# A change to a kernel

A Trainium2 kernel in raw Bass. Each change is traced through the code before it is run; then its result is given, and at the end why.

## The inputs

From the reference program:

~~~python
D_MODEL = 1024
BATCH = 1
SEQ = 512
DEPTH = 2
EPS = 1e-6
NEG_INF = -1e30
FORCED_SCORE = 1e9
NSA_HEADS = 8
NSA_KV_GROUPS = 2
NSA_HEAD_DIM = 64
CMP_BLOCK = 32
CMP_STRIDE = 16
CMP_HIDDEN = 256
SEL_BLOCK = 64
SEL_TOP_N = 16
WINDOW = 512
NSA_Q_BLOCK = 64
MLA_HEADS = 8
MLA_Q_RANK = 256
MLA_KV_RANK = 128
MLA_NOPE_DIM = 64
MLA_ROPE_DIM = 32
MLA_V_DIM = 64
ROPE_THETA = 10000.0
ATTN_Q_BLOCK = 128
REL_BUCKETS = 32
REL_MAX_DIST = 128
CONV_WIDTH = 3
D_FF = 2816
N_EXPERTS = 8
TOP_K = 2
D_FF_EXPERT = 1408
MOE_ROW_BLOCK = 256
NSA_Q_W = NSA_HEADS * NSA_HEAD_DIM
NSA_KV_W = NSA_KV_GROUPS * NSA_HEAD_DIM
NSA_GATE_W = NSA_HEADS * 3
EVEN_IN_SIZES = (NSA_Q_W,) + (NSA_KV_W,) * 6 + (NSA_GATE_W, MLA_Q_RANK, MLA_KV_RANK, MLA_ROPE_DIM)
EVEN_IN_W = sum(EVEN_IN_SIZES)
MIX_OUT_W = NSA_HEADS * NSA_HEAD_DIM + MLA_HEADS * MLA_V_DIM
CHUNK = 64
SSM_WIDTH = D_MODEL // 4
SSM_GROUP = 16
SSM_GROUPS = SSM_WIDTH // SSM_GROUP
SSM_STATE = 64
GMLP_WIDTH = D_MODEL // 4
def setup_inputs(seed=0):
    out = dict(first_inputs(seed))
    for name, value in second_inputs(seed + 1).items():
        if name != "x":
            out[name + "_2"] = value
    return out
def setup_inputs(seed=0):
    import zlib
    import numpy as np
    out = dict(_drawn_inputs(seed))
    spreads = {}
    factors = {'nsa_q_norm': 7.212,
     'nsa_k_norm': 3.805,
     'nsa_cmp_pos': 2.939,
     'mla_cq_norm': 3.705,
     'mla_ckv_norm': 3.895,
     'mla_q_norm': 4.744,
     'mla_k_norm': 5.407,
     'moe_b_router': 3.222,
     'attn_norm_g_2': 3.213,
     'ssm_a_re_2': 64.0,
     'ssm_a_im_2': 38.568,
     'ssm_log_dt_2': 40.048,
     'ssm_b_re_2': 53.88,
     'ssm_b_im_2': 53.64,
     'ssm_c_re_2': 54.096,
     'ssm_c_im_2': 54.704,
     'ssm_b_glu_2': 64.0,
     'gmlp_v_g_2': 8.0,
     'gmlp_b_s_2': 7.371,
     'q_norm_g_2': 8.0,
     'k_norm_g_2': 8.0,
     'lambda_k2_2': 3.829,
     'subln_g_2': 40.933,
     'ffn_norm_g_2': 4.272,
     'conv_b_2': 4.24}
    for name, (base, spread) in spreads.items():
        noise = np.random.default_rng([zlib.crc32(name.encode()), seed]).standard_normal(out[name].shape)
        drawn = base * np.exp(spread * noise) if base else spread * noise
        out[name] = jnp.asarray(drawn.astype(out[name].dtype))
    for name, factor in factors.items():
        out[name] = (out[name] * factor).astype(out[name].dtype)
    return out
~~~

## The kernel

This version passes the check below. Parts that the changes do not touch are left out, as marked.

~~~python
import math
from contextlib import ExitStack
import numpy as np
# ... lines 4 to 9 stand in the diff
P = 128
T = 512
NT = T // P
D = 1024
KD = D // P
HN, DH = 8, 64
NC = 31
QK = 96
FF = 2816
# ... lines 19 to 24 stand in the diff
BIG = -1e30
BUCKETS, MAX_DIST = 32, 128
REV = T + P
BANKS = 8
SLOTS = 5
SLOT = KD * 256
ROUND = 12582912.0
TWO_PI_HI = 6.28125
TWO_PI_LO = 2 * math.pi - 6.28125
CONST = {}
# ... lines 35 to 41 stand in the diff
CONSTS = _at
def shape_constants():
    f = np.float32
    c = np.zeros((P, CONSTS), f)
    def put(name, a):
        at, w = CONST[name]
        a = np.asarray(a, f)
        c[:a.shape[0], at:at + w] = a
# ... lines 50 to 55 left out
    for m, start, half in ((rotm, 64, 16), (rotd, 0, 32), (rotd, 64, 32)):
# ... lines 57 to 70 left out
    put("sinm", np.concatenate([np.zeros((64, T)), np.sin(a), np.sin(a)]))
    a = angles(32)
    put("cosd", np.concatenate([np.cos(a)] * 4))
    put("sind", np.concatenate([np.sin(a)] * 4))
    b = np.zeros((P, 8, 8))
    for j in range(8):
        for p in range(P):
# ... lines 78 to 84 stand in the diff
    li = np.array([0.8 - 0.6 * math.exp(-0.3 * i) for i in range(L2)])
    put("linit", np.tile(li, (P, 1)))
    put("omli", np.tile(1 - li, (P, 1)))
    dist = T - 1 - np.arange(REV)
    n = np.maximum(dist, 0)
# ... lines 90 to 98 left out
def build(nc, A, out, upto=99):
    ctx = ExitStack()
    with ctx:
        def sb(name, n):
            return ctx.enter_context(nc.sbuf_tensor(name, [P, n], F32))
        x = sb("x", NT * D)[:, :].rearrange("p (t d) -> p t d", t=NT)
        xnT = sb("xnT", KD * T)[:, :].rearrange("p (k t) -> p k t", k=KD)
# ... lines 106 to 116 stand in the diff
            ap = arena[:, base:base + n]
            if len(dims) == 2:
                return ap.rearrange("p (a b) -> p a b", a=dims[0])
            return ap
        def c(name):
            at, w = CONST[name]
            return cst[:, at:at + w]
# ... lines 124 to 135 left out
        SCR = 22784
# ... lines 137 to 143 left out
        xn = region(SCR, 2, D)
# ... lines 145 to 156 left out
        hid = region(0, KF, T)
        sg = region(SCR, 2, T)
        acc = region(SCR, 4, T)
        gg = region(SCR + 4 * T, 2, T)
# ... lines 161 to 166 stand in the diff
        kD = region(5120, 4, T)
        vD = region(7168, NT, T)
        cosT = region(9216, 8, T)
        sinT = region(13312, 8, T)
# ... lines 171 to 188 left out
        def small_cols(n, of=small):
            at = _s[0]
            _s[0] += n
            return small[:, at:at + n]
        ssq = small_cols(4)
        lnv = small_cols(4)
        rstd = small_cols(4)
# ... lines 196 to 200 left out
        lg = small_cols(32)
        m8 = small_cols(32)
        i8 = small_cols(32)
        i8f = small_cols(8)
        dlt = small_cols(4)
        edl = small_cols(4)
# ... lines 207 to 212 stand in the diff
        sub_s = small_cols(16)
        sub_l = small_cols(16)
        sub_r = small_cols(16)
        S5_AT, at5 = {}, 0
        for name, w in [(v, 8) for v in ("dt", "redt", "th", "dtc", "r", "sin", "cos", "sarg", "carg", "turns", "t0",
# ... lines 218 to 221 left out
        def s5(name):
            at, w = S5_AT[name]
            return sp_[:, at:at + w]
        made = {}
        def S(name):
            if name not in made:
                made[name] = ctx.enter_context(nc.semaphore(name))
            return made[name]
# ... lines 230 to 247 stand in the diff
        col = {}
        def add_rows(name, n, parts):
            col[name] = sum(r[0] for r in rows)
            rows.append((n, parts))
        for name in ("ev_mix_norm", "ev_ffn_norm", "od_mix_norm", "od_ffn_norm"):
# ... lines 253 to 273 left out
        def row_pieces():
            at = 0
# ... lines 276 to 285 left out
        def vcol(name, i=0, n=1):
            at = col[name] + i
            return vec[:, at:at + n]
        def group(name, raws, n_rows, width, mean, gains, dst, rot=None, final=None):
# ... lines 290 to 311 left out
        for h in range(HN):
            g, th = h // 4, h % 4
            gp = slice(64 * g, 64 * g + 64)
            for b, kind in enumerate(("cmp", "sel", "win")):
                units1.append(dict(
# ... lines 317 to 321 left out
                    dst=lambda t, h=h: otok[:, t, h * 64:h * 64 + 64]))
        for h in range(8):
            units1.append(dict(
# ... lines 325 to 328 left out
                dst=lambda t, h=h: otok[:, t, 512 + h * 64:512 + h * 64 + 64]))
        units2 = []
        for h in range(4):
            for cc in range(2):
                cp = slice(64 * cc, 64 * cc + 64)
                units2.append(dict(
# ... lines 335 to 338 left out
                    dst=lambda t, h=h: ot2[:, t, 256 + h * P:256 + (h + 1) * P]))
# ... lines 340 to 344 left out
        def bias_of(u, t):
            n = keys_of(u, t)
            if u["kind"] == "cmp":
                at = T - P + NC - P * t
# ... lines 349 to 352 left out
        NORMS = ["ev_mix", "ev_ffn", "od_mix", "od_ffn", "at0", "ff0", "at1", "ff1"]
        norm_gain = {"ev_mix": ("ev_mix_norm", 0), "ev_ffn": ("ev_ffn_norm", 0), "od_mix": ("od_mix_norm", 0),
                     "od_ffn": ("od_ffn_norm", 0), "at0": ("attn_norm_g_2", 0), "at1": ("attn_norm_g_2", 8),
# ... lines 356 to 390 stand in the diff
                    release_by(key)
                return ins
            def norm_stage(s):
                i = NORMS.index(s)
                for t in range(NT):
                    pe.wait_ge(S("xn_scaled"), NT * i + t + 1)
                    for half in range(2):
# ... lines 398 to 404 stand in the diff
            sq_at = [0]
            rot_at = [0]
            rope_n = [0]
            def normed(groups, tag, mm):
                raw_n = []
                for i in range(len(groups) + 2):
# ... lines 411 to 424 left out
                    if 0 <= i - 2 < len(groups) and groups[i - 2]["rot"]:
# ... lines 426 to 431 left out
                        src = rp if g["rot"] == "m" else rp2
# ... lines 433 to 466 left out
            def turn_mix(s, src, tiles, first):
                for t in range(NT):
                    for half in range((tiles + 3) // 4):
                        ps = claim(("mt", s, t, half))
                        for k in range(min(4, tiles - 4 * half)):
                            kk = 4 * half + k
                            ins = pe.transpose(ps[:, k * P:(k + 1) * P], src[:, t, kk * P:(kk + 1) * P], c("ident"))
                        fill(ins, ("mt", s, t, half))
                wait_drained(pe, ("mt", s, NT - 1, (tiles + 3) // 4 - 1))
            def tmajor(s, kh, lhs, W, c0=0, halves=2):
                for n in range(halves):
# ... lines 478 to 484 stand in the diff
                                                w[:, (k - k0) * 512:(k - k0 + 1) * 512],
                                                start=k == 0, stop=k == kh - 1)
# ... lines 487 to 503 stand in the diff
                    ps = claim(("t5", h, a))
                    fill(pe.matmul(ps[:, 0:w], relw[0:33, h, :], t5hot[0:33, a:a + w], start=True, stop=True),
                         ("t5", h, a))
# ... lines 507 to 514 left out
            def mm1(g):
                name = g["name"]
                key = ("g1", name, "raw", 0)
                if name in ("q0", "q2"):
                    t0 = int(name[1])
                    parts = [(64 * (2 * (t - t0) + gr), KD, 64, W_in[:, 256 * gr + 64 * t:256 * gr + 64 * t + 64], 256)
# ... lines 521 to 525 left out
                elif name == "ks":
                    for kv in range(2):
                        at = 512 + P * kv
# ... lines 529 to 534 left out
                elif name == "kw":
# ... lines 536 to 551 left out
                    chunks[ks_chunk][2] = filled_sem(key)
# ... lines 553 to 636 left out
            wait_drained(pe, ("up", "ffn1", KF - 1, 1))
# ... lines 638 to 641 left out
            W = A["od_w_in"][0]
# ... lines 643 to 650 left out
            wait_drained(pe, ("od", KD - 1, "b"))
# ... lines 652 to 654 left out
            norm_stage("od_ffn")
            w = chunk((0, KD, 8, A["moe_w_router"][0]))
            ps = claim(("router",))
            for t in range(NT):
                for k in range(KD):
                    ins = pe.matmul(ps[:, t * 8:(t + 1) * 8], xnT[:, k, t * P:(t + 1) * P], w[:, k * 8:(k + 1) * 8],
# ... lines 661 to 670 stand in the diff
                norm_stage(f"at{l}")
                W = A["w_in_2"][l]
                w = chunk((0, KD, 256, W[:, 0:256]))
                fmajor(("u", l, 0), w, 256, 0, P)
                fmajor(("u", l, 1), w, 256, P, P, release=True)
                tmajor(f"ugv{l}", KD, lambda k: xnT[:, k, :], W, c0=256, halves=1)
                tmajor(f"vd{l}", KD, lambda k: xnT[:, k, :], W, c0=1792, halves=1)
                def mm2(g, l=l, W=W):
                    h = int(g["name"][2])
                    at = 768 if g["name"][1] == "q" else 1280
# ... lines 681 to 733 left out
                wait_drained(pe, ("dn", f"vd{l}", 0, NT - 1))
# ... lines 735 to 741 left out
                up_pairs(f"ffn2_{l}", KF, A["w_up_2"][l][:, 0:FF], A["w_up_2"][l][:, FF:2 * FF])
                pe.wait_ge(S("gated"), KF * (l + 1))
                tmajor(f"ffn2_{l}", KF, lambda k: hid[:, k, :], A["w_down_2"][l])
                if upto <= 7 + 2 * l:
                    return
        @block.sync
# ... lines 748 to 756 stand in the diff
                    base = slot * SLOT + (at if pitch != w else at)
                    if pitch == w:
                        dst = ring[:, base:base + kn * w].rearrange("p (k n) -> p k n", k=kn)
# ... lines 760 to 766 stand in the diff
            sp.wait_ge(S("out_written"), 16 * NT)
        @block.scalar
        def _(act):
            n_link = [0]
            def link(ins):
                n_link[0] += 1
                ins.then_inc(S("act_chain"), 1)
                act.wait_ge(S("act_chain"), n_link[0])
            def drain(ins, key):
                ins.then_inc(drained_sem(key), 1)
# ... lines 777 to 780 left out
            for dst, src in row_pieces():
                act.dma_start(dst, src).then_inc(S("rows_in"), 16)
            for h in range(HN):
                for a, w in ((0, 512), (512, REV - 512)):
                    ps = wait_filled(act, ("t5", h, a))
                    drain(act.activation(t5rows[:, h, a:a + w], ps[:, 0:w], ACT.Copy), ("t5", h, a))
# ... lines 787 to 793 left out
            def norm_stage(s):
# ... lines 795 to 798 left out
                for t in range(NT):
                    if i:
                        wait_drained(act, ("dn", norm_after[s], 1, t))
                    link(act.activation(junk, x[:, t, :], ACT.Square, accum_out=ssq[:, t:t + 1]))
                link(act.activation(lnv, ssq, ACT.Ln, scale=1.0 / D, bias=c("eps")))
                link(act.activation(rstd, lnv, ACT.Exp, scale=-0.5))
# ... lines 805 to 811 stand in the diff
            drained_raw = []
            def normed(groups, tag, pre):
                for i in range(len(groups) + 1):
                    if i < len(groups):
# ... lines 816 to 823 left out
                    if i >= 1:
# ... lines 825 to 830 left out
                        drain(act.activation(rt[0:r, n % 2, 0:w], ps[0:r, 0:w], ACT.Ln, bias=c("eps")[0:r]), key)
# ... lines 832 to 835 left out
            def attention(stage):
                base, todo = steps[stage]
                for i in range(-2, len(todo)):
# ... lines 839 to 848 left out
                    if 0 <= i + 1 < len(todo):
# ... lines 850 to 857 left out
                        drain(act.activation(pT_buf[0:w, j % 2, 0:kts * P], ps[0:w, 0:kts * P], ACT.Copy), ("T", j))
            def turn_mix(s, tiles, first):
                for t in range(NT):
                    for half in range((tiles + 3) // 4):
                        ps = wait_filled(act, ("mt", s, t, half))
                        n = min(4, tiles - 4 * half)
                        k0 = first + 4 * half
                        drain(act.activation(xnT[:, k0:k0 + n, t * P:(t + 1) * P],
# ... lines 866 to 868 left out
            def pre1(g):
                if g["name"] == "kw":
                    for kv in range(2):
                        for gr in range(2):
# ... lines 873 to 876 left out
                            drain(act.activation(z[64:128, 0:T - 1], ps[64:128, 1:T], ACT.Copy), key)
                elif g["name"] == "cq":
                    for t in range(NT):
                        ps = wait_filled(act, ("vs", t))
                        act.activation(vsw[:, t, :], ps[:, 0:256], ACT.Copy)
                        drain(act.activation(gat[:, t * 24:(t + 1) * 24], ps[:, 256:280], ACT.Sigmoid), ("vs", t))
                elif g["name"] == "kc":
                    ps = wait_filled(act, ("kr",))
                    drain(act.activation(krT[64:96, :], ps[64:96, :], ACT.Copy), ("kr",))
                    for kv in range(2):
                        for m in range(2):
                            ps = wait_filled(act, ("ch", kv, m))
                            at = (2 * kv + m) * 62
                            drain(act.activation(chid[:, at:at + 62], ps[:, 0:62], ACT.Gelu_apprx_tanh), ("ch", kv, m))
                elif g["name"] == "mq0":
                    ps = wait_filled(act, ("vcr",))
                    drain(act.activation(vc[0:NC, :], ps[0:NC, 0:P], ACT.Copy), ("vcr",))
            normed(groups1, "g1", pre1)
            for t in range(NT):
                ps = wait_filled(act, ("vm", t))
                drain(act.activation(vm[:, t, :], ps[:, :], ACT.Copy), ("vm", t))
            attention("a1")
            turn_mix("m1", 8, 0)
            if upto <= 2:
                return
# ... lines 902 to 908 stand in the diff
                    key = ("up", s, j, 0)
                    if n >= 2:
# ... lines 911 to 917 stand in the diff
            norm_stage("od_mix")
            for j in range(KD):
                key = ("od", j, "c")
# ... lines 921 to 923 left out
                drain(act.activation(cs[:, j % 2, :], ps[:, :], ACT.Copy), key)
            if upto <= 4:
                return
# ... lines 927 to 934 stand in the diff
            for l in range(L2):
                norm_stage(f"at{l}")
                for a in range(2):
                    ps = wait_filled(act, ("u", l, a))
                    drain(act.activation(uT[:, a, :], ps[:, :], ACT.Copy), ("u", l, a))
                for s, dst in ((f"ugv{l}", ugv), (f"vd{l}", vD)):
                    for t in range(NT):
                        key = ("dn", s, 0, t)
                        ps = wait_filled(act, key)
                        drain(act.activation(dst[:, t, :], ps[:, :], ACT.Copy), key)
# ... lines 945 to 949 left out
                act.activation(s5("dtc"), dt, ACT.Copy).then_inc(S("s5_dt"), 1)
# ... lines 951 to 954 left out
                for m, dst in (("B", BT), ("C", CT)):
                    for half in range(4):
                        key = ("s5" + m, l, half)
                        ps = wait_filled(act, key)
                        drain(act.activation(dst[:, 4 * half:4 * half + 4, :],
                                             ps[:, :].rearrange("p (a b) -> p a b", a=4), ACT.Copy,
                                             scale=-1.0 if m == "C" and half >= 2 else 1.0), key)
# ... lines 962 to 964 left out
                for m in range(2):
                    ps = wait_filled(act, ("glu", l, m))
                    drain(act.activation(sgl[:, m, :], ps[:, :], ACT.Sigmoid, bias=vcol("ssm_b_glu_2", 2 * l + m)),
# ... lines 968 to 971 left out
                act.activation(s5("rstd"), lnv, ACT.Exp, scale=-0.5).then_inc(S("v_rms"), 1)
                ps = wait_filled(act, ("wt", l))
                drain(act.activation(wT, ps[:, :].rearrange("p (a b) -> p a b", a=4), ACT.Copy), ("wt", l))
# ... lines 975 to 990 left out
                for j in range(KF + 1):
                    if j < KF:
                        n = up2[0]
                        for a in range(2):
# ... lines 995 to 998 left out
                            act.activation(acc[:, 2 * a + n % 2, :], ps[:, :], ACT.Identity,
                                           scale=vcol("conv_w_2", 132 * l + 88 + f), bias=vcol("conv_b_2", 44 * l + f))\
# ... lines 1001 to 1010 left out
        def _(pool):
# ... lines 1012 to 1066 left out
        def _(dve):
            n_link = [0]
            def link(ins):
                n_link[0] += 1
                ins.then_inc(S("dve_chain"), 1)
                dve.wait_ge(S("dve_chain"), n_link[0])
            def drain(ins, key):
                ins.then_inc(drained_sem(key), 1)
# ... lines 1075 to 1093 left out
            def normed(groups, tag, pre):
                for i in range(len(groups) + 1):
                    if i < len(groups):
# ... lines 1097 to 1101 left out
                        for a in range(g["raws"]):
# ... lines 1103 to 1105 left out
                            dst = g["dst"][a]
                            if dst is None:
                                m = rope_n[0]
                                rope_n[0] += 1
                                dst = (rp if g["rot"] == "m" else rp2)[0:r, m % 2, :]
# ... lines 1111 to 1126 left out
            def attention(stage, gate):
                base, todo = steps[stage]
                for i in range(-3, len(todo)):
                    if i + 3 < len(todo):
# ... lines 1131 to 1137 left out
                        drain(dve.tensor_tensor_reduce(out=s_buf[:, j % 3, 0:n], in0=ps[:, 0:n], in1=bias_of(u, t),
                                                       scale=1.0, scalar=-3e38, op0=ALU.add, op1=ALU.max,
                                                       accum_out=mx[:, j % 8:j % 8 + 1]), key)
                        wait_drained(dve, key)
                        dve.tensor_scalar(nmx[:, j % 8:j % 8 + 1], mx[:, j % 8:j % 8 + 1], -u["scale"], None, ALU.mult)\
                           .then_inc(S("negmax_ready"), 1)
                    if i >= 0:
# ... lines 1145 to 1154 left out
                        dst = u["dst"](t)
                        if u["first"]:
                            drain(dve.tensor_scalar(dst, ps[:, 0:u["vw"]], cf, None, ALU.mult), key)
                        else:
                            drain(dve.scalar_tensor_tensor(out=dst, in0=ps[:, 0:u["vw"]], scalar=cf, in1=dst,
                                                           op0=ALU.mult, op1=ALU.add), key)
            def add_down(s, weight=None):
                for n in range(2):
                    for t in range(NT):
                        key = ("dn", s, n, t)
                        ps = wait_filled(dve, key)
                        xs = x[:, t, n * 512:(n + 1) * 512]
                        if weight is None:
                            drain(dve.tensor_tensor(xs, ps[:, :], xs, ALU.add), key)
                        else:
                            drain(dve.scalar_tensor_tensor(out=xs, in0=ps[:, :], scalar=weight(t), in1=xs,
                                                           op0=ALU.mult, op1=ALU.add), key)
            norm_stage("ev_mix")
            def pre1(g):
                if g["name"] == "cq":
                    wait_drained(dve, ("cz", 1, 1))
                    for kv in range(2):
                        for gr in range(2):
                            z = Z[:, 2 * kv + gr, :].rearrange("p (c b two) -> p two b c", b=8, two=2)
                            xv = X[:, kv, :].rearrange("p (i n) -> p i n", i=16)
                            for a in range(2):
                                e = vcol("nsa_cmp_pos", 16 * kv + 8 * a, 8).unsqueeze(2).broadcast_to([P, 8, NC])
                                dve.tensor_tensor(xv[:, 8 * a:8 * a + 8, gr * NC:(gr + 1) * NC],
                                                  z[:, 0, :, a:a + NC], e, ALU.add).then_inc(S("blocks_ready"), 1)
# ... lines 1184 to 1186 left out
            link(dve.tensor_scalar(g0, g0, c("rows31"), None, ALU.mult))
            dve.wait_ge(S("band_in"), 16 * HN)
            def gate1(u, t):
                if u["kind"] == "mla":
                    return None
                at = t * 24 + u["h"] * 3 + u["b"]
                return gat[:, at:at + 1]
            attention("a1", gate1)
            add_down("out1")
            if upto <= 2:
# ... lines 1197 to 1210 stand in the diff
                return
            norm_stage("od_mix")
            for j in range(KD):
                wait_drained(dve, ("od", j, "c"))
                ps = wait_filled(dve, ("od", j, "u"))
                drain(dve.tensor_tensor(cu[:, j % 2, :], ps[:, :], cs[:, j % 2, :], ALU.mult), ("od", j, "u"))
# ... lines 1217 to 1225 left out
                if j % 2 == 1:
                    for i in (j - 1, j):
                        key = ("od", i, "b")
                        ps = wait_filled(dve, key)
                        drain(dve.tensor_tensor(hid[:, i, :], ps[:, :], cacc[:, i % 2, :], ALU.mult), key)
# ... lines 1231 to 1237 left out
            drain(dve.tensor_tensor(r3(lg), r3(ps[:, 0:32]), brt.unsqueeze(1).broadcast_to([P, NT, 8]), ALU.add),
# ... lines 1239 to 1247 left out
            dve.tensor_tensor(dlt, r3(m8)[:, :, 1], r3(m8)[:, :, 0], ALU.subtract).then_inc(S("top2_ready"), 1)
            dve.wait_ge(S("top2_exp"), 1)
            link(dve.tensor_scalar(dlt, edl, 1.0, None, ALU.add))
            link(dve.reciprocal(w12[:, 0:4], dlt))
# ... lines 1252 to 1265 stand in the diff
            def add_y(l, j):
                key = ("yp", l, j)
                a = j // 4
                ps = wait_filled(dve, key)
                if j % 4 == 0:
                    drain(dve.scalar_tensor_tensor(out=yg[:, a, :], in0=uT[:, a, :],
                                                   scalar=vcol("ssm_d_2", 2 * l + a), in1=ps[:, :],
                                                   op0=ALU.mult, op1=ALU.add), key)
                else:
                    wait_drained(dve, ("yp", l, j - 1))
                    drain(dve.tensor_tensor(yg[:, a, :], yg[:, a, :], ps[:, :], ALU.add), key)
            for l in range(L2):
# ... lines 1278 to 1397 left out
                    dve.scalar_tensor_tensor(out=vn[:, t, :], in0=ugv[:, t, 256:512], scalar=s5("rstd")[:, t:t + 1],
                                             in1=vgain, op0=ALU.mult, op1=ALU.mult).then_inc(S("vn_ready"), 1)
                for a in range(2):
                    ins = dve.tensor_tensor_reduce(out=lamjunk[:, 64 * a:64 * a + 64], in0=lamrow[:, 2 * a, :], in1=lamrow[:, 2 * a + 1, :],
                                                   scale=1.0, scalar=0.0, op0=ALU.mult, op1=ALU.add,
# ... lines 1403 to 1460 left out
def kernel(**inputs):
# ... lines 1462 to 1465 left out
    arrays, A = {}, {}
    consts, t5 = shape_constants()
    named = [(n, _np.ascontiguousarray(inputs[n])) for n in _INS] + [("constants", consts), ("t5_table", t5)]
    for name, a in named:
        arrays[f"in_{name}"] = a
        A[name] = nc.dram_tensor(f"in_{name}", a.shape, mybir.dt.from_np(a.dtype), kind="ExternalInput").ap()
# ... lines 1472 to 1475 left out
~~~

## The check

Each version is built for the chip and then run in the instruction-level simulator with its race detector on. The run must end, and the outputs must be finite and agree with the reference within bounds. A version can fail by a data race, a semaphore race, a deadlock, NaN or inf, wrong values, a read of memory that it has not written, or a refusal by the build. The simulator fills memory that was never written with NaN and refuses most reads of bytes that still belong to an earlier tile.

## Change 1, to the kernel above

~~~diff
--- before.py
+++ after.py
@@ -4,6 +4,8 @@
 import concourse.bass as bass
 from concourse import mybir
 F32 = mybir.dt.float32
+F32R = mybir.dt.float32r
+I32 = mybir.dt.int32
 U32 = mybir.dt.uint32
 ALU = mybir.AluOpType
 ACT = mybir.ActivationFunctionType
@@ -19,6 +21,9 @@
 KF = FF // P
 NE, FE = 8, 1408
 KE = FE // P
+CAP = 160
+TAIL = CAP - P
+PER_BANK = 512 // CAP
 L2 = 2
 OT2 = 768
 EPS = 1e-6
@@ -35,7 +40,7 @@
 _at = 0
 for _name, _w in (("ident", P), ("mean64", P), ("mean256", P), ("mean128", P), ("mean96", QK),
                   ("rotm", QK), ("rotd", P), ("bandm", T), ("bandd", T), ("cosm", T), ("sinm", T),
-                  ("cosd", T), ("sind", T), ("maskb", 64), ("maskc", 8), ("iota8", 8), ("rows31", 1),
+                  ("cosd", T), ("sind", T), ("maskb", 64), ("maskc", 8), ("iota", CAP), ("before", P), ("rows31", 1),
                   ("eps", 1), ("one", 1), ("linit", L2), ("omli", L2)):
     CONST[_name] = (_at, _w)
     _at += _w
@@ -78,7 +83,8 @@
             b[p, j, (2 * j + p // 64) % 8] = 1
     put("maskb", b.reshape(P, 64))
     put("maskc", (np.arange(P)[:, None] // 16 == np.arange(8)[None, :]))
-    put("iota8", np.tile(np.arange(8), (P, 1)))
+    put("iota", np.tile(np.arange(CAP), (P, 1)))
+    put("before", np.triu(np.full((P, P), 1 / P), 1))
     put("rows31", (np.arange(P)[:, None] >= NC))
     put("eps", np.full((P, 1), EPS))
     put("one", np.ones((P, 1)))
@@ -106,11 +112,15 @@
         ring = sb("ring", SLOTS * SLOT)
         cst = sb("cst", CONSTS)
         vec = sb("vec", 640)
+        turns = ExitStack()
+        scat_r = turns.enter_context(nc.sbuf_tensor("moe_scatter", [P, 6 * D], F32R))
+        turns.close()
         arena = sb("arena", 26880)
         krT = sb("krT", T)
-        small = sb("small", 700)
+        small = sb("small", 770)
         sp_ = sb("s5small", 1500)
         psum = [ctx.enter_context(nc.psum_tensor(f"bank{i}", [P, 512], F32)) for i in range(BANKS)]
+        most_i = ctx.enter_context(nc.sbuf_tensor("most_i", [P, 1], I32))
         t5_dram = nc.dram_tensor("t5_skew", (P * HN * REV,), F32).ap()
         def region(base, *dims):
             n = int(np.prod(dims))
@@ -161,6 +171,15 @@
         cs = region(SCR, 2, T)
         cu = region(SCR + 2 * T, 2, T)
         cacc = region(SCR + 4 * T, 2, T)
+        slotT = scat_r[:, 0:2 * D].rearrange("p (e b t) -> p e b t", e=2, b=2)
+        y_hi = scat_r[:, 2 * D:4 * D].rearrange("p (b d) -> p b d", b=2)
+        y_lo = scat_r[:, 4 * D:6 * D].rearrange("p (b d) -> p b d", b=2)
+        onehot = region(6 * D, NT, CAP)
+        xg = region(6 * D + 640, KD, CAP)
+        hidE = region(6 * D + 1920, KE, CAP)
+        yT = region(6 * D + 3680, KD, CAP)
+        sgE = region(6 * D + 4960, 2, CAP)
+        xn4 = region(12544, NT, D)
         uT = region(0, 2, T)
         ugv = region(1024, NT, T)
         qD = region(3072, 4, T)
@@ -207,6 +226,9 @@
         w12 = small_cols(8)
         wtok = small_cols(32)
         wtmp = small_cols(32)
+        routed = small_cols(32)
+        slot_of = small_cols(32)
+        most = small_cols(1)
         brt = small_cols(8)
         lam = small_cols(8)
         log_dt = small_cols(L2 * 16)
@@ -230,18 +252,24 @@
         bank_filled = [S(f"bank_filled{i}") for i in range(BANKS)]
         bank_drained = [S(f"bank_drained{i}") for i in range(BANKS)]
         slot_landed = [S(f"slot_landed{i}") for i in range(SLOTS)]
+        over_filled = [S(f"over_filled{i}") for i in range(BANKS)]
+        over_drained = [S(f"over_drained{i}") for i in range(BANKS)]
+        over_landed = [S(f"over_landed{i}") for i in range(SLOTS)]
         number = {}
-        chunks = []
-        landed = [0] * SLOTS
+        tiles = {False: 0, True: 0}
+        chunks, over_chunks = [], []
+        landed, landed_over = [0] * SLOTS, [0] * SLOTS
+        def over(key):
+            return len(key) > 1 and str(key[1]).startswith("over")
         def filled_sem(key):
-            return bank_filled[number[key] % BANKS], number[key] // BANKS + 1
+            return (over_filled if over(key) else bank_filled)[number[key] % BANKS], number[key] // BANKS + 1
         def bank(key):
             return psum[number[key] % BANKS]
         def wait_filled(eng, key):
             eng.wait_ge(*filled_sem(key))
             return bank(key)
         def drained_sem(key):
-            return bank_drained[number[key] % BANKS]
+            return (over_drained if over(key) else bank_drained)[number[key] % BANKS]
         def wait_drained(eng, key):
             eng.wait_ge(drained_sem(key), number[key] // BANKS + 1)
         rows = []
@@ -356,35 +384,38 @@
                      "ff0": ("ffn_norm_g_2", 0), "ff1": ("ffn_norm_g_2", 8)}
         norm_after = {"ev_ffn": "out1", "od_mix": "ffn1", "od_ffn": "out_od", "at0": f"moe{NE - 1}",
                       "ff0": "out2_0", "at1": "ffn2_0", "ff1": "out2_1"}
+        before_over = []
         last_down = {2: "out1", 3: "ffn1", 4: "out_od", 5: f"moe{NE - 1}", 6: "out2_0", 7: "ffn2_0",
                      8: "out2_1"}.get(upto, "ffn2_1")
-        pair_base = {"ffn1": 0, "moe": KF}
+        def xn_of(s, t):
+            return xn4[:, t, :] if s == "od_ffn" else xn[:, t % 2, :]
         block = ctx.enter_context(nc.Block())
         @block.tensor
         def _(pe):
             def claim(key):
-                n = len(number)
+                n = tiles[over(key)]
+                tiles[over(key)] += 1
                 assert key not in number, key
                 number[key] = n
                 if n >= BANKS:
-                    pe.wait_ge(bank_drained[n % BANKS], n // BANKS)
+                    pe.wait_ge(drained_sem(key), n // BANKS)
                 return psum[n % BANKS]
             def fill(ins, key):
-                ins.then_inc(bank_filled[number[key] % BANKS], 1)
-            def chunk(*parts):
-                n = len(chunks)
-                slot = n % SLOTS
-                landed[slot] += 16 * len(parts)
-                chunks.append([slot, parts, None])
-                pe.wait_ge(slot_landed[slot], landed[slot])
+                ins.then_inc(filled_sem(key)[0], 1)
+            def chunk(*parts, over=False):
+                queue, count = (over_chunks, landed_over) if over else (chunks, landed)
+                slot = len(queue) % SLOTS
+                count[slot] += 16 * len(parts)
+                queue.append([slot, parts, None])
+                pe.wait_ge((over_landed if over else slot_landed)[slot], count[slot])
                 return ring[:, slot * SLOT:(slot + 1) * SLOT]
             def release_by(key, back=1):
-                chunks[-back][2] = filled_sem(key)
-            def fmajor(key, w, width, at, m, release=False, rows_at=0, reuse=None):
+                (over_chunks if over(key) else chunks)[-back][2] = filled_sem(key)
+            def fmajor(key, w, width, at, m, release=False, rows_at=0, reuse=None, src=xnT, n=T):
                 ps = claim(key) if reuse is None else reuse
                 for k in range(KD):
-                    ins = pe.matmul(ps[rows_at:rows_at + m, :], w[:, k * width + at:k * width + at + m],
-                                    xnT[:, k, :], start=k == 0, stop=k == KD - 1)
+                    ins = pe.matmul(ps[rows_at:rows_at + m, 0:n], w[:, k * width + at:k * width + at + m],
+                                    src[:, k, :], start=k == 0, stop=k == KD - 1)
                 if reuse is None:
                     fill(ins, key)
                 if release:
@@ -398,7 +429,7 @@
                         ps = claim(("nt", s, t, half))
                         for k in range(4):
                             kk = 4 * half + k
-                            ins = pe.transpose(ps[:, k * P:(k + 1) * P], xn[:, t % 2, kk * P:(kk + 1) * P],
+                            ins = pe.transpose(ps[:, k * P:(k + 1) * P], xn_of(s, t)[:, kk * P:(kk + 1) * P],
                                                c("ident"))
                         fill(ins, ("nt", s, t, half))
                 wait_drained(pe, ("nt", s, NT - 1, 1))
@@ -478,7 +509,8 @@
                     ps = [claim(("dn", s, n, t)) for t in range(NT)]
                     for k0 in range(0, kh, 4):
                         kn = min(4, kh - k0)
-                        w = chunk((0, kn, 512, W[k0 * P:(k0 + kn) * P, c0 + n * 512:c0 + (n + 1) * 512]))
+                        w = chunk((0, kn, 512, W[k0 * P:(k0 + kn) * P, c0 + n * 512:c0 + (n + 1) * 512]),
+                                  over=s.startswith("over"))
                         for k in range(k0, k0 + kn):
                             for t in range(NT):
                                 ins = pe.matmul(ps[t][:, :], lhs(k)[:, t * P:(t + 1) * P],
@@ -487,17 +519,22 @@
                                 if k == kh - 1:
                                     fill(ins, ("dn", s, n, t))
                         if k0 + kn < kh:
-                            used[0] += 1
-                            ins.then_inc(S("rows_used"), 1)
-                            chunks[-1][2] = (S("rows_used"), used[0])
+                            o = s.startswith("over")
+                            used[o] += 1
+                            sem = S("over_rows_used" if o else "rows_used")
+                            ins.then_inc(sem, 1)
+                            (over_chunks if o else chunks)[-1][2] = (sem, used[o])
                         else:
                             release_by(("dn", s, n, NT - 1))
-            used = [0]
-            def up_pairs(s, n_pairs, Wa, Wb):
+            used = [0, 0]
+            def up_pairs(s, n_pairs, Wa, Wb, src=xnT, width=T, after_first=None):
                 for j in range(n_pairs):
-                    w = chunk((0, KD, P, Wa[:, j * P:(j + 1) * P]), (KD * P, KD, P, Wb[:, j * P:(j + 1) * P]))
-                    fmajor(("up", s, j, 0), w, P, 0, P)
-                    fmajor(("up", s, j, 1), w[:, KD * P:], P, 0, P, release=True)
+                    w = chunk((0, KD, P, Wa[:, j * P:(j + 1) * P]), (KD * P, KD, P, Wb[:, j * P:(j + 1) * P]),
+                              over=s.startswith("over"))
+                    fmajor(("up", s, j, 0), w, P, 0, P, src=src, n=width)
+                    fmajor(("up", s, j, 1), w[:, KD * P:], P, 0, P, release=True, src=src, n=width)
+                    if j == 0 and after_first:
+                        after_first()
             pe.wait_ge(S("t5_in"), 1)
             for h in range(HN):
                 for a, w in ((0, 512), (512, REV - 512)):
@@ -661,10 +698,93 @@
                                     start=k == 0, stop=k == KD - 1)
             fill(ins, ("router",))
             release_by(("router",))
+            ps = claim(("places",))
+            pe.wait_ge(S("routed_ready"), 1)
+            for t in range(NT):
+                for a in range(t + 1):
+                    pe.matmul(ps[:, t * 8:(t + 1) * 8], c("before" if a == t else "mean128"),
+                              routed[:, a * 8:(a + 1) * 8], start=a == 0, stop=a == t)
+            for t in range(NT):
+                ins = pe.matmul(ps[:, 32:40], c("mean128"), routed[:, t * 8:(t + 1) * 8], start=t == 0,
+                                stop=t == NT - 1)
+            fill(ins, ("places",))
+            def gather(e):
+                pe.wait_ge(S("onehot_ready"), e + 1)
+                for k0 in range(0, KD, PER_BANK):
+                    ps = claim(("xg", e, k0))
+                    for k in range(k0, min(KD, k0 + PER_BANK)):
+                        for t in range(NT):
+                            ins = pe.matmul(ps[:, (k - k0) * CAP:(k - k0 + 1) * CAP], xn4[:, t, k * P:(k + 1) * P],
+                                            onehot[:, t, :], start=t == 0, stop=t == NT - 1)
+                    fill(ins, ("xg", e, k0))
+                for b, w in ((0, P), (1, TAIL)):
+                    ps = claim(("oh", e, b))
+                    for t in range(NT):
+                        ins = pe.transpose(ps[0:w, t * P:(t + 1) * P], onehot[:, t, b * P:b * P + w], c("ident"))
+                    fill(ins, ("oh", e, b))
+            def turn_y(e, half):
+                if half:
+                    wait_drained(pe, ("yt", e, 2 * PER_BANK))
+                else:
+                    wait_drained(pe, ("yt", e, PER_BANK))
+                for b, w in ((0, P), (1, TAIL)):
+                    ps = claim(("yb", e, half, b))
+                    for q in range(4):
+                        ins = pe.transpose(ps[0:w, q * P:(q + 1) * P], yT[:, 4 * half + q, b * P:b * P + w],
+                                           c("ident"))
+                    fill(ins, ("yb", e, half, b))
+            def scatter(e):
+                for half in range(2):
+                    for b in range(2):
+                        wait_drained(pe, ("yb", e, half, b))
+                wait_drained(pe, ("oh", e, 1))
+                for n in range(2):
+                    for t in range(NT):
+                        ps = claim(("dn", f"moe{e}", n, t))
+                        for b, w in ((0, P), (1, TAIL)):
+                            for part in (y_hi, y_lo):
+                                ins = pe.matmul(ps[:, :], slotT[0:w, e % 2, b, t * P:(t + 1) * P],
+                                                part[0:w, b, n * 512:(n + 1) * 512],
+                                                start=b == 0 and part is y_hi, stop=b == 1 and part is y_lo)
+                        fill(ins, ("dn", f"moe{e}", n, t))
+            gather(0)
             for e in range(NE):
-                up_pairs(f"moe{e}", KE, A["moe_w_gate"][0, e], A["moe_w_up"][0, e])
+                wait_drained(pe, ("xg", e, 2 * PER_BANK))
+                up_pairs(f"moe{e}", KE, A["moe_w_gate"][0, e], A["moe_w_up"][0, e], xg, CAP,
+                         (lambda e=e: turn_y(e - 1, 1)) if e else None)
+                if e:
+                    scatter(e - 1)
+                if e + 1 < NE:
+                    gather(e + 1)
                 wait_drained(pe, ("up", f"moe{e}", KE - 1, 1))
-                tmajor(f"moe{e}", KE, lambda k, e=e: hid[:, 11 * (e % 2) + k, :], A["moe_w_down"][0, e])
+                for m0 in range(0, KD, PER_BANK):
+                    ps = claim(("yt", e, m0))
+                    for m in range(m0, min(KD, m0 + PER_BANK)):
+                        w = chunk((0, KE, P, A["moe_w_down"][0, e][:, m * P:(m + 1) * P]))
+                        for k in range(KE):
+                            ins = pe.matmul(ps[:, (m - m0) * CAP:(m - m0 + 1) * CAP], w[:, k * P:(k + 1) * P],
+                                            hidE[:, k, :], start=k == 0, stop=k == KE - 1)
+                        if m + 1 < min(KD, m0 + PER_BANK):
+                            used[0] += 1
+                            ins.then_inc(S("rows_used"), 1)
+                            chunks[-1][2] = (S("rows_used"), used[0])
+                    fill(ins, ("yt", e, m0))
+                    release_by(("yt", e, m0))
+                turn_y(e, 0)
+            turn_y(NE - 1, 1)
+            scatter(NE - 1)
+            before_over.append(len(chunks))
+            n_tokens = pe.value_load(most_i[0:1, 0:1], min_val=0, max_val=T)
+            with pe.If(n_tokens > CAP):
+                for i in range(BANKS):
+                    n = tiles[False] - 1 - i
+                    pe.wait_ge(bank_drained[n % BANKS], n // BANKS + 1)
+                for e in range(NE):
+                    up_pairs(f"over{e}", KE, A["moe_w_gate"][0, e], A["moe_w_up"][0, e])
+                    wait_drained(pe, ("up", f"over{e}", KE - 1, 1))
+                    tmajor(f"over{e}", KE, lambda k, e=e: hid[:, 11 * (e % 2) + k, :], A["moe_w_down"][0, e])
+                for t in range(NT):
+                    wait_drained(pe, ("dn", f"over{NE - 1}", 1, t))
             if upto <= 5:
                 return
             for l in range(L2):
@@ -748,9 +868,10 @@
         def _(sp):
             for t in range(NT):
                 sp.dma_start(x[:, t, :], A["x"][0, t * P:(t + 1) * P, :]).then_inc(S("x_in"), 16)
-            for n, (slot, parts, _) in enumerate(chunks):
+            def load(queue, n, sems):
+                slot, parts, _ = queue[n]
                 if n >= SLOTS:
-                    sp.wait_ge(*chunks[n - SLOTS][2])
+                    sp.wait_ge(*queue[n - SLOTS][2])
                 for part in parts:
                     at, kn, w, src = part[:4]
                     pitch = part[4] if len(part) > 4 else w
@@ -760,7 +881,20 @@
                     else:
                         dst = ring[:, slot * SLOT:slot * SLOT + kn * pitch].rearrange(
                             "p (k n) -> p k n", k=kn)[:, :, at:at + w]
-                    sp.dma_start(dst, src.rearrange("(k p) n -> p k n", p=P)).then_inc(slot_landed[slot], 16)
+                    sp.dma_start(dst, src.rearrange("(k p) n -> p k n", p=P)).then_inc(sems[slot], 16)
+            for n in range(len(chunks) + 1):
+                if n in before_over:
+                    sp.wait_ge(S("most_ready"), 1)
+                    n_tokens = sp.value_load(most_i[0:1, 0:1], min_val=0, max_val=T)
+                    with sp.If(n_tokens > CAP):
+                        for q in range(n - SLOTS, n):
+                            sp.wait_ge(*chunks[q][2])
+                        for q in range(len(over_chunks)):
+                            load(over_chunks, q, over_landed)
+                        for t in range(NT):
+                            wait_drained(sp, ("dn", f"over{NE - 1}", 1, t))
+                if n < len(chunks):
+                    load(chunks, n, slot_landed)
             for t in range(NT):
                 wait_drained(sp, ("dn", last_down, 1, t))
                 sp.dma_start(out[0, t * P:(t + 1) * P, :], x[:, t, :]).then_inc(S("out_written"), 16)
@@ -805,7 +939,7 @@
                 for t in range(NT):
                     if t >= 2:
                         wait_filled(act, ("nt", s, t - 2, 1))
-                    act.activation(xn[:, t % 2, :], x[:, t, :], ACT.Copy, scale=rstd[:, t:t + 1])\
+                    act.activation(xn_of(s, t), x[:, t, :], ACT.Copy, scale=rstd[:, t:t + 1])\
                        .then_inc(S("xn_scaled"), 1)
             sq_n = [0]
             rt_n = [0]
@@ -902,7 +1036,7 @@
             norm_stage("ev_ffn")
             pair = [0]
             pair_keys = []
-            def silu_pairs(s, n_pairs):
+            def silu_pairs(s, n_pairs, buf=sg, width=T, after_first=None):
                 for j in range(n_pairs):
                     n = pair[0]
                     pair[0] += 1
@@ -911,7 +1045,9 @@
                         wait_drained(act, pair_keys[n - 2])
                     pair_keys.append(("up", s, j, 1))
                     ps = wait_filled(act, key)
-                    drain(act.activation(sg[:, n % 2, :], ps[:, :], ACT.Silu), key)
+                    drain(act.activation(buf[:, n % 2, :], ps[:, 0:width], ACT.Silu), key)
+                    if j == 0 and after_first:
+                        after_first()
             silu_pairs("ffn1", KF)
             if upto <= 3:
                 return
@@ -927,8 +1063,42 @@
             norm_stage("od_ffn")
             act.wait_ge(S("top2_ready"), 1)
             act.activation(edl, dlt, ACT.Exp).then_inc(S("top2_exp"), 1)
+            def gather(e):
+                for k0 in range(0, KD, PER_BANK):
+                    ps = wait_filled(act, ("xg", e, k0))
+                    for k in range(k0, min(KD, k0 + PER_BANK)):
+                        ins = act.activation(xg[:, k, :], ps[:, (k - k0) * CAP:(k - k0 + 1) * CAP], ACT.Copy,
+                                             scale=vcol("od_ffn_norm", k))
+                    drain(ins, ("xg", e, k0))
+                if e >= 2:
+                    wait_filled(act, ("dn", f"moe{e - 2}", 1, NT - 1))
+                for b, w in ((0, P), (1, TAIL)):
+                    ps = wait_filled(act, ("oh", e, b))
+                    drain(act.activation(slotT[0:w, e % 2, b, :], ps[0:w, :], ACT.Copy), ("oh", e, b))
+            def turn_y(e, half):
+                for b, w in ((0, P), (1, TAIL)):
+                    ps = wait_filled(act, ("yb", e, half, b))
+                    act.activation(y_hi[0:w, b, half * 512:(half + 1) * 512], ps[0:w, :], ACT.Copy)\
+                       .then_inc(S("y_rounded"), 1)
+            gather(0)
             for e in range(NE):
-                silu_pairs(f"moe{e}", KE)
+                silu_pairs(f"moe{e}", KE, sgE, CAP, (lambda e=e: turn_y(e - 1, 1)) if e else None)
+                if e + 1 < NE:
+                    gather(e + 1)
+                for m0 in range(0, KD, PER_BANK):
+                    n = min(KD, m0 + PER_BANK) - m0
+                    ps = wait_filled(act, ("yt", e, m0))
+                    drain(act.activation(yT[:, m0:m0 + n, :], ps[:, 0:n * CAP].rearrange("p (k n) -> p k n", k=n),
+                                         ACT.Copy), ("yt", e, m0))
+                turn_y(e, 0)
+            turn_y(NE - 1, 1)
+            n_tokens = act.value_load(most_i[0:1, 0:1], min_val=0, max_val=T)
+            with act.If(n_tokens > CAP):
+                pair[0], pair_keys[:] = 0, []
+                for e in range(NE):
+                    silu_pairs(f"over{e}", KE)
+                for t in range(NT):
+                    wait_drained(act, ("dn", f"over{NE - 1}", 1, t))
             if upto <= 5:
                 return
             up2 = [0]
@@ -1197,14 +1367,16 @@
                 return
             norm_stage("ev_ffn")
             pair = [0]
-            def gated_pairs(s, n_pairs, at):
+            def gated_pairs(s, n_pairs, at, dst=hid, buf=sg, width=T, after_first=None):
                 for j in range(n_pairs):
                     n = pair[0]
                     pair[0] += 1
                     wait_drained(dve, ("up", s, j, 0))
                     key = ("up", s, j, 1)
                     ps = wait_filled(dve, key)
-                    drain(dve.tensor_tensor(hid[:, at + j, :], ps[:, :], sg[:, n % 2, :], ALU.mult), key)
+                    drain(dve.tensor_tensor(dst[:, at + j, :], ps[:, 0:width], buf[:, n % 2, :], ALU.mult), key)
+                    if j == 0 and after_first:
+                        after_first()
             gated_pairs("ffn1", KF, 0)
             add_down("ffn1")
             if upto <= 3:
@@ -1252,14 +1424,57 @@
             link(dve.tensor_tensor(w12[:, 4:8], edl, w12[:, 0:4], ALU.mult))
             for a, dst in ((0, wtok), (1, wtmp)):
                 idx = i8f3[:, a, :].unsqueeze(2).broadcast_to([P, NT, 8])
-                io = c("iota8").unsqueeze(1).broadcast_to([P, NT, 8])
+                io = c("iota")[:, 0:8].unsqueeze(1).broadcast_to([P, NT, 8])
                 link(dve.tensor_tensor(r3(dst), io, idx, ALU.is_equal))
+                if a == 0:
+                    link(dve.tensor_copy(routed, dst))
+                else:
+                    dve.tensor_tensor(routed, routed, dst, ALU.add).then_inc(S("routed_ready"), 1)
                 link(dve.tensor_tensor(r3(dst), r3(dst), w12[:, 4 * a:4 * a + 4].unsqueeze(2).broadcast_to([P, NT, 8]),
                                        ALU.mult))
             link(dve.tensor_tensor(wtok, wtok, wtmp, ALU.add))
+            ps = wait_filled(dve, ("places",))
+            link(dve.tensor_scalar(slot_of, ps[:, 0:32], float(P), 1.0, ALU.mult, ALU.add))
+            link(dve.tensor_tensor(slot_of, slot_of, routed, ALU.mult))
+            link(dve.tensor_scalar(slot_of, slot_of, -1.0, None, ALU.add))
+            link(dve.max(m8[:, 0:8], ps[:, 32:40]))
+            drain(dve.tensor_scalar(most, m8[:, 0:1], float(P), None, ALU.mult), ("places",))
+            wait_drained(dve, ("places",))
+            dve.tensor_copy(most_i[:, :], most).then_inc(S("most_ready"), 1)
+            def one_hot(e):
+                if e:
+                    wait_filled(dve, ("oh", e - 1, 1))
+                for t in range(NT):
+                    ins = dve.tensor_scalar(onehot[:, t, :], c("iota"), slot_of[:, t * 8 + e:t * 8 + e + 1], None,
+                                            ALU.is_equal)
+                ins.then_inc(S("onehot_ready"), 1)
+            def split_y(e, half):
+                for b, w in ((0, P), (1, TAIL)):
+                    n = 4 * e + 2 * half + b
+                    dve.wait_ge(S("y_rounded"), n + 1)
+                    key = ("yb", e, half, b)
+                    ps = wait_filled(dve, key)
+                    cols = slice(half * 512, (half + 1) * 512)
+                    drain(dve.tensor_tensor(y_lo[0:w, b, cols], ps[0:w, :], y_hi[0:w, b, cols].bitcast(F32),
+                                            ALU.subtract), key)
+            one_hot(0)
             for e in range(NE):
-                gated_pairs(f"moe{e}", KE, 11 * (e % 2))
-                add_down(f"moe{e}", lambda t, e=e: wtok[:, t * 8 + e:t * 8 + e + 1])
+                if e + 1 < NE:
+                    one_hot(e + 1)
+                gated_pairs(f"moe{e}", KE, 0, hidE, sgE, CAP, (lambda e=e: split_y(e - 1, 1)) if e else None)
+                if e:
+                    add_down(f"moe{e - 1}", lambda t, e=e: wtok[:, t * 8 + e - 1:t * 8 + e])
+                split_y(e, 0)
+            split_y(NE - 1, 1)
+            add_down(f"moe{NE - 1}", lambda t: wtok[:, t * 8 + NE - 1:t * 8 + NE])
+            n_tokens = dve.value_load(most_i[0:1, 0:1], min_val=0, max_val=T)
+            with dve.If(n_tokens > CAP):
+                link(dve.tensor_scalar(wtmp, slot_of, float(CAP), None, ALU.is_ge))
+                link(dve.tensor_tensor(wtok, wtok, wtmp, ALU.mult))
+                pair[0] = 0
+                for e in range(NE):
+                    gated_pairs(f"over{e}", KE, 11 * (e % 2))
+                    add_down(f"over{e}", lambda t, e=e: wtok[:, t * 8 + e:t * 8 + e + 1])
             if upto <= 5:
                 return
             up2 = [0]
~~~

### Trace

1. The hunks in order.
- Dtypes F32R and I32, constants CAP=160, TAIL=32, PER_BANK=3.
- Constant table: `iota` (160 wide) replaces `iota8`, and `before` is added.
- `scat_r` is allocated, closed, and followed by `arena`; `small` grows to 770; `most_i` is added.
- Regions `onehot`, `xg`, `hidE`, `yT`, `sgE`, `xn4`; columns `routed`, `slot_of`, `most`.
- A second set of bank and slot semaphores for keys "over…".
- TensorE: places, gather, scatter, turn_y, transposed down projection, and an `If`.
- SP: `load` plus an `If`. ScalarE: gather and y copies plus an `If`. VectorE: slots, one-hots, split, plus an `If`.

2. Does SBUF still fit? In words per partition: x 4096, xnT 4096, ring 10240, cst 832+3072+367=4271, vec 640, arena 26880, krT 512, small 770, s5small 1500, most_i 1. The sum is 53006 words, or 212,024 bytes. The Trainium skill (SBUF page) gives about 208 KiB usable. The printed allocations fit, with about 800 bytes over.

3. Do the new regions collide? `onehot` is 6144 to 6784, `xg` to 8064, `hidE` to 9824, `yT` to 11104, `sgE` to 11424, `xn4` 12544 to 16640. `scat_r` is 6144 words at the arena's start, below `onehot`. The old tenant `hid` tiles 0 to 7 (0 to 4096) was last read by out_od, and the od_ffn norm waits for its drains. No overlap among live printed names.

4. Is the slot arithmetic right? `before[p,m]=1/128` for p<m, so `ps` holds earlier counts over 128. Times 128, plus 1, times `routed`, minus 1 gives the slot, or -1 when unrouted. Token tiles a<t enter through `mean128`. `routed` is read by TensorE after `routed_ready`, and `slot_of` reads it after places is filled. Each accumulation group in the bank finishes before the next `start`, so a cleared bit harms no open sum.

5. Can a gather read or overwrite early? `one_hot(1)` waits for `("oh",0,1)`, the last TensorE read of `onehot` for expert 0; matmuls complete in program order by the skill's TensorE page. `xg` for expert 1 is written after `("xg",1,0)` fills, which follows all up matmuls of expert 0. `slotT[e%2]` for e=2 waits for dn of moe0. Closed.

6. Do the y buffers race? `y_rounded` reaches 4e+2half+b+1 in ScalarE's order; VectorE waits on exactly that before reading the same bank, so the two do not read together. `y_hi` for (e,0) waits for yb(e,0), issued by TensorE after scatter(e-1). `yT` half 0 needs tiles 0 to 3, covered by yt(e,3); half 1 needs 4 to 7, covered by yt(e,6). Rows beyond 32 of the tail block are neither written nor read. `slotT` and both y parts are F32R on both sides of the scatter matmul.

7. Does the bank ring cycle lock? For e=1: up pairs, with turn_y(0,1) after pair 0; then scatter(0) claims eight banks, which VectorE empties in `add_down("moe0")` after its gated pairs; gather(2) then needs `onehot_ready` 3, raised by one_hot(2) at the top of VectorE's e=1. For e=7 no gather follows, and the tail runs turn_y, scatter, add_down in matching order. No cycle on the taken-for-granted path.

8. Are the `If` counters balanced when the branch is skipped? Most are separate: `over_filled`, `over_drained`, `over_landed`, `over_rows_used`, and `tiles[True]`. TensorE, SP and ScalarE raise only these inside the branch. SP waits for `most_ready` first; the other engines reach their `value_load` after waits that follow VectorE's write.

9. Is every counter of VectorE's branch separate too? Inside `with dve.If(n_tokens > CAP):` stand `link(dve.tensor_scalar(wtmp, …))` and `link(dve.tensor_tensor(wtok, …))`. `link` does `n_link[0] += 1`, `then_inc(S("dve_chain"), 1)`, `wait_ge(S("dve_chain"), n_link[0])`. The Python count rises by 2 while the program is built, whether or not the branch runs. The semaphore rises only if the branch runs.

10. Take N links before the `If`. Taken: dve_chain is N+2, and the next link waits for N+3, which it meets by its own increment. Skipped: dve_chain is N; the next link raises it to N+1 and waits for N+3. Its only further increments sit behind that wait in VectorE's own stream, so VectorE stops there for ever. No printed line raises `dve_chain` elsewhere.

11. Is a link used after the `If`? The VectorE body for the two later layers lies mostly in lines left out. They hold the S5 angle work on small dependent columns (`turns`, `sin`, `cos`, `r`), which needs same-engine waits by the skill's VectorE page; `link` is this kernel's tool for that. The printed remainder shows none, so this part is likely, not shown.

12. Is the branch skipped? Mean load is 512·2/8=128 tokens per expert, and the fallback is for more than 160. The router draw is not computable here. The capacity and the rarely entered fallback suggest the test's maximum stays at or below 160, though a skewed router could exceed it.

13. If the branch is taken, the fallback holds: TensorE waits for the last eight main tiles to drain, SP waits for the last five main chunks, `wtok` is masked by `slot_of >= 160`, and SP resumes only after over7's drains. Values then come out right.

14. Weighing: data hazards, space and arithmetic close. The remaining fault is the `dve_chain` target running two ahead of the semaphore on a skipped branch. It is certain on every schedule once the branch is skipped and a later link exists. The forecast is a hang on VectorE at its first link after the mixture of experts, with a pass only if the overflow branch runs or no link follows.

Verdict before the run: it deadlocks (chance of passing: 27 in 100).

### Result

The version deadlocked.

~~~text
DeadlockException: Deadlock detected!
simulate(): machine quiescent with 41 timeline(s) still parked — deadlock:
  core 0 I-13111: parked on SemWait { wait: SyncWait { sync_type: semaphore, id: 100, ant_name: Some("bank_filled0"), wait_mode: sem_ge_imm, wait_value: Some(130), wait_reg: None }, receive_overhead_ns: 0 }
  core 0 I-15462: parked on SemWait { wait: SyncWait { sync_type: semaphore, id: 177, ant_name: Some("s5_args"), wait_mode: sem_ge_imm, wait_value: Some(1), wait_reg: None }, receive_overhead_ns: 8 }
  core 0 I-16569: parked on SemWait { wait: SyncWait { sync_type: semaphore, id: 188, ant_name: Some("bu_products"), wait_mode: sem_ge_imm, wait_value: Some(1), wait_reg: None }, receive_overhead_ns: 35 }
[cut]
~~~

## Trying a fix

Steps 9 and 10 fit: the two `link` calls in the skipped branch put later `dve_chain` targets two too high. The waits on `s5_args` 1, `bu_products` 1 and `bank_filled0` 130 are likely downstream; the cut message shows no `dve_chain` wait. The branch needs its own counter.

~~~diff
--- before.py
+++ after.py
@@ -1470,6 +1470,8 @@
             n_tokens = dve.value_load(most_i[0:1, 0:1], min_val=0, max_val=T)
             with dve.If(n_tokens > CAP):
-                link(dve.tensor_scalar(wtmp, slot_of, float(CAP), None, ALU.is_ge))
-                link(dve.tensor_tensor(wtok, wtok, wtmp, ALU.mult))
+                dve.tensor_scalar(wtmp, slot_of, float(CAP), None, ALU.is_ge).then_inc(S("over_chain"), 1)
+                dve.wait_ge(S("over_chain"), 1)
+                dve.tensor_tensor(wtok, wtok, wtmp, ALU.mult).then_inc(S("over_chain"), 1)
+                dve.wait_ge(S("over_chain"), 2)
                 pair[0] = 0
                 for e in range(NE):
~~~

Skipped, the branch now leaves both the Python count and `dve_chain` at N, so the next link waits for N+1. Taken, `over_chain` orders the mask, the product and the later reads of `wtok` as before. One more semaphore counts against the 256 on the core, of which some are reserved, with the total partly in left-out lines. The two later layers have not yet run to their end with this change, so a hidden fault there is the main risk. Chance of passing: 84 in 100.

The patched version passed the check.

The run confirms that the check ends and its values pass with the two `link` calls off `dve_chain`; it does not show the taken branch's values (the patched version was not run on a chip). The patch cures the fault and gives up one more semaphore. "The branch needs its own counter" is too strong: both links moved before the `If` would balance the count too. The printed lines show no other place to mend.

## Why change 1 failed

A semaphore wait whose target counts, at build time, every increment the semaphore gets before it, and behind which all its further increments stand in the waiting engine's own stream, is met only if each of the counted increments also executes. The rule comes from the code, from the Python count in `link`. Before the change, the printed lines held no run-time `If`, so each `link` that they show ran and the count and the semaphore rose together.

A chip would hang as well when the branch is skipped (not run): the hang guide of the Trainium skill lists unsatisfiable semaphore waits as a cause.

The trace in hindsight. The forecast was right. Steps 9 and 10 decided it. The recounts hold: 53006 words are 212,024 bytes, about 800 under the usable space, and the region bounds agree.

Steps 11 and 12 rested on left-out lines and on a guess about the router's load. The deadlock, and the pass of the patched version, which changes only these two links, bear both out: had the branch run, or had no later wait used the count of `link`, the two links would have left no wait unmet.

To carry over. When a kernel puts instructions under a run-time `If`, check each helper called there for a counter kept in Python at build time whose semaphore is also waited on after the branch.
